# A change to a kernel

A Trainium2 kernel in raw Bass. Each change is traced through the code before it is run; then its result is given, and at the end why.

## The inputs

From the reference program:

~~~python
D_MODEL = 1024
BATCH = 1
SEQ = 256
DEPTH = 1
MEM_LEN = 256
EPS = 1e-5
NEG = -1e30
RET_HEADS = 4
RET_DK = 64
RET_DV = 128
RET_CHUNK = 128
MOBA_HEADS = 8
MOBA_HD = 64
MOBA_BLOCK = 256
MOBA_TOPK = 3
MOBA_QCHUNK = 32
MEM_HEADS = 4
MEM_HD = 128
N_BRANCH = 3
N_EXPERTS = 32
TOP_K = 4
D_FF = D_MODEL
SWIGLU_LIMIT = 7.0
SWIGLU_ALPHA = 1.702
MOE_BLOCK = 256
RET_Q = RET_HEADS * RET_DK
RET_V = RET_HEADS * RET_DV
MOBA_W = MOBA_HEADS * MOBA_HD
MEM_W = MEM_HEADS * MEM_HD
IN_SPLITS = (RET_Q, RET_Q, RET_V, RET_V, MOBA_W, MOBA_W, MOBA_W, MEM_W, N_BRANCH * D_MODEL)
D_IN = sum(IN_SPLITS)
SPLIT_POINTS = tuple(int(v) for v in np.cumsum(IN_SPLITS)[:-1])
kernel_name = "hybrid_retention_moba_memory_moe"
_drawn_inputs = setup_inputs
def setup_inputs(seed: int = 0) -> dict:
    key = jax.random.key(seed)
    ks = jax.random.split(key, 24)
    f32 = jnp.float32
    def nrm(k, shape, fan_in):
        return jax.random.normal(k, shape, f32) * (fan_in ** -0.5)
    def gain(k, shape):
        return 1.0 + 0.02 * jax.random.normal(k, shape, f32)
    L = DEPTH
    return {
        "x": jax.random.normal(ks[0], (BATCH, SEQ, D_MODEL), f32),
        "mem": jax.random.normal(ks[1], (BATCH, MEM_LEN, D_MODEL), f32),
        "g_mix": gain(ks[2], (L, D_MODEL)),
        "w_in": nrm(ks[3], (L, D_MODEL, D_IN), D_MODEL),
        "b_gate": 0.01 * jax.random.normal(ks[4], (L, N_BRANCH * D_MODEL), f32),
        "g_ret_out": gain(ks[5], (L, RET_DV)),
        "g_moba_q": gain(ks[6], (L, MOBA_HD)),
        "g_moba_k": gain(ks[7], (L, MOBA_HD)),
        "g_mem": gain(ks[8], (L, D_MODEL)),
        "w_mem_kv": nrm(ks[9], (L, D_MODEL, 2 * MEM_W), D_MODEL),
        "g_mem_q": gain(ks[10], (L, MEM_HD)),
        "g_mem_k": gain(ks[11], (L, MEM_HD)),
        "w_br_ret": nrm(ks[12], (L, RET_V, D_MODEL), RET_V),
        "w_br_moba": nrm(ks[13], (L, MOBA_W, D_MODEL), MOBA_W),
        "w_br_mem": nrm(ks[14], (L, MEM_W, D_MODEL), MEM_W),
        "w_out": nrm(ks[15], (L, D_MODEL, D_MODEL), D_MODEL),
        "g_ffn": gain(ks[16], (L, D_MODEL)),
        "w_router": nrm(ks[17], (L, D_MODEL, N_EXPERTS), D_MODEL),
        "b_router": 0.01 * jax.random.normal(ks[18], (L, N_EXPERTS), f32),
        "w_mlp1": nrm(ks[19], (L, N_EXPERTS, D_MODEL, 2 * D_FF), D_MODEL),
        "b_mlp1": 0.01 * jax.random.normal(ks[20], (L, N_EXPERTS, 2 * D_FF), f32),
        "w_mlp2": nrm(ks[21], (L, N_EXPERTS, D_FF, D_MODEL), D_FF),
        "b_mlp2": 0.01 * jax.random.normal(ks[22], (L, N_EXPERTS, D_MODEL), f32),
    }
def setup_inputs(seed=0):
    import zlib
    import numpy as np
    out = dict(_drawn_inputs(seed))
    spreads = {}
    factors = {'b_gate': 3.87,
     'g_moba_q': 11.473,
     'g_moba_k': 2.851,
     'g_mem': 4.56,
     'g_mem_q': 2.995,
     'g_mem_k': 2.812,
     'b_mlp1': 21.599,
     'b_mlp2': 24.789,
     'g_ret_out': 5.028,
     'b_router': 3.814,
     'g_ffn': 2.829}
    for name, (base, spread) in spreads.items():
        noise = np.random.default_rng([zlib.crc32(name.encode()), seed]).standard_normal(out[name].shape)
        drawn = base * np.exp(spread * noise) if base else spread * noise
        out[name] = __import__('jax').numpy.asarray(drawn.astype(out[name].dtype))
    for name, factor in factors.items():
        out[name] = (out[name] * factor).astype(out[name].dtype)
    return out
~~~

## The kernel

This version passes the check below. Parts that the changes do not touch are left out, as marked.

~~~python
import concourse.bass as bass
from concourse import mybir
from contextlib import ExitStack
F32 = mybir.dt.float32
F32R = mybir.dt.float32r
I32 = mybir.dt.int32
U32 = mybir.dt.uint32
ALU = mybir.AluOpType
ACT = mybir.ActivationFunctionType
AX = mybir.AxisListType
P = 128
S = 256
TT = S // P
D = 1024
KC = D // P
EPS = 1e-5
RET_H, RET_DK, RET_DV = 4, 64, 128
MOBA_H, MOBA_HD = 8, 64
MEM_H, MEM_HD = 4, 128
NE = 32
TOPK = 4
# ... lines 22 to 28 stand in the diff
GROUPS += [(f"gate{i}", KC) for i in range(6)]
BRANCH_ORDER = [(n, br) for n in range(2) for br in ("moba", "ret", "mem")]
GROUPS += [(f"br_{br}{n}", 4) for n, br in BRANCH_ORDER]
GROUPS += [(f"out{n}", KC) for n in range(2)]
GI = {name: i for i, (name, _) in enumerate(GROUPS)}
# ... lines 34 to 62 left out
def schedule():
# ... lines 64 to 98 left out
    for i, (n, br) in enumerate(BRANCH_ORDER):
# ... lines 100 to 102 left out
        if i == 4:
            steps += tasks(*[("yT", 0, t) for t in tiles])
    steps += [("split", rest.pop(0)), ("group", "out0")] + tasks(*[("yT", 1, t) for t in tiles])
    steps += [("split", rest.pop(0)), ("half", "out0")]
    steps += [("group", "out1")] + tasks(*[("xT", t, 0) for t in tiles])
    steps += [("half", "out1")] + tasks(*[("xT", t, 1) for t in tiles]) + tasks(("pos",))
    assert not rest and sorted(s[1] for s in steps if s[0] == "split") == SPLIT_UNITS
# ... lines 110 to 117 stand in the diff
ROUTE = ["lg0", "lg1", "max0", "max1", "mi0", "mi1", "nv", "if", "oh0", "oh1", "m0", "m1", "posm", "rse", "w4", "ow0", "ow1",
         "g0", "g1", "g3", "n", "off", "offr", "s1", "s2", "s3", "t1", "t2", "u1", "u2", "u3", "si", "sz",
         "posi", "gi", "bsel", "it"]
PARTS = [s[1:] for s in schedule() if s[0] == "task" and (s[1] in ("oT", "yT"))]
RI = {n: i + 1 for i, n in enumerate(ROUTE)}
STEPS = schedule()
TASKS = {s[1:]: n for n, s in enumerate([s for s in STEPS if s[0] == "task"])}
N_TASKS = len(TASKS)
def host_constants():
    import numpy as np
    i = np.arange(P, dtype=np.float64)[:, None]
    t = np.arange(S, dtype=np.float64)[None, :]
    diff = t - i
    decay = np.zeros((P, RET_H, 384))
    for h in range(RET_H):
        lg = np.log1p(-np.exp2(-5.0 - h))
        d = np.where(diff >= 0, np.exp(np.maximum(diff, 0) * lg), 0.0) * RET_DK ** -0.5
        decay[:, h, 0:S] = d
        decay[:, h, S:384] = d[:, 0:P]
    alibi = np.zeros((P, TT, S))
    for tt in range(TT):
        dist = (i + P * tt) - t
        alibi[:, tt, :] = np.where(dist >= 0, -dist, -1e33)
    misc = np.zeros((P, MISC))
    misc[:, 0:P] = np.eye(P)
    misc[:, P:2 * P] = (i < i.T)
    misc[:, 2 * P:3 * P] = 1.0
    misc[:, 3 * P:4 * P] = np.arange(P)[None, :] % SL
    misc[:, 4 * P:4 * P + 32] = np.arange(32)[None, :]
    misc[:, 4 * P + 32] = i[:, 0]
    misc[:, 4 * P + 33:4 * P + 36] = [SL, 2 * SL, 3 * SL]
# ... lines 149 to 154 stand in the diff
    ctx = ExitStack()
    with ctx:
        def sem(name):
            return ctx.enter_context(nc.semaphore(name))
# ... lines 159 to 169 left out
        X = sb("X", [P, TT, D])
        first = ExitStack()
        hTh = sb("hTh", [P, KC, S], F32R, scope=first)
        first.close()
        hT = sb("hT", [P, KC, S])
        first = ExitStack()
        mTl = sb("mTl", [P, KC, S], F32R, scope=first)
        first.close()
        hx = sb("hx", [P, TT, D])
        first = ExitStack()
        mTh = sb("mTh", [P, KC, S], F32R, scope=first)
        first.close()
        mT = sb("mT", [P, KC, S])
        misc = sb("misc", [P, MISC])
        ident, before, ones, slotn = (misc[:, i * P:(i + 1) * P] for i in range(4))
        iota32 = misc[:, 4 * P:4 * P + 32]
# ... lines 186 to 191 stand in the diff
        brt = sb("brt", [P, NE])
        gains = sb("gains", [P, 3 * KC + 5])
        gcol = gains[:, 0:2 * KC]
        fcol = gains[:, 2 * KC:3 * KC]
        qgain = gains[:, 3 * KC:]
        stat = sb("stat", [P, 3, 16 * len(NORMS)])
# ... lines 198 to 200 left out
        lg = sb("lg", [P, TT, NE])
        v8 = sb("v8", [P, TT, 8])
        i8 = sb("i8", [P, TT, 8], U32)
        i8f = sb("i8f", [P, TT, 8])
        nv = sb("nv", [P, TT])
        e4 = sb("e4", [P, TT, 4])
# ... lines 207 to 212 stand in the diff
        tabT = sb("tabT", [NE, 2, S])
        PG = sb("PG", [P, 2, TT, MAX_ITEMS])
        posi, gi = PG[:, 0, :, :], PG[:, 1, :, :]
        posm, G = posi[:, :, 0:NE], gi[:, :, 0:NE]
# ... lines 217 to 219 left out
        qTs = {g: sb(f"qT_{g}", [P, 4, S], scope=mix) for g in Q_GROUPS}
# ... lines 221 to 223 left out
        oTp = {br: [sb(f"oT_{br}{p}", [P, 4, S], F32R, scope=mix) for p in range(2)] for br in ("moba", "ret", "mem")}
# ... lines 225 to 237 left out
        sq = gates[:, 0, 0:D]
# ... lines 239 to 242 left out
        xT = hx[:, :, :].rearrange("p t (k s) -> p (t k) s", s=S)
# ... lines 244 to 260 left out
        SG = sb("SG", [P, TT, SL])
# ... lines 262 to 272 left out
        PS = ctx.enter_context(nc.psum_tensor("PS", [P, 4096], F32))
        banks = [PS[:, i * 512:(i + 1) * 512] for i in range(8)]
        pair = [PS[:, i * 1024:(i + 1) * 1024].rearrange("p (t n) -> p t n", t=TT) for i in range(2)]
# ... lines 276 to 284 left out
        mem_in, const_in, table_in, bcast_in, b1_in, b2_in = (sem(n) for n in ("mem_in", "const_in", "table_in", "bcast_in", "b1_in", "b2_in"))
        unit_used = sem("unit_used")
        task_done = sem("task_done")
# ... lines 288 to 294 left out
        rcp_done = sem("rcp_done")
        sig_done = sem("sig_done")
        y_done = sem("y_done")
# ... lines 298 to 303 stand in the diff
        warm = sem("warm")
        wh_done, wl_done = sem("wh_done"), sem("wl_done")
        hTh_done, hTl_done = sem("hTh_done"), sem("hTl_done")
        part_high = sem("part_high")
        bias_in = [sem(f"bias_in{i}") for i in range(2)]
        rout = sem("rout")
# ... lines 310 to 313 left out
        sg_done = sem("sg_done")
# ... lines 315 to 325 left out
        N_CONST, N_TABLE, N_BCAST = 1, 2, 3
        gains_in = sem("gains_in")
        def sigmoid_gate(act, i):
            act.wait_ge(pair_sem(f"gate{i}"), GI[f"gate{i}"] // 2 + 1)
# ... lines 330 to 332 left out
        def in_sbuf(eng, key):
            n = TASKS[key]
            eng.wait_ge(bank_read[n % 4], n // 4 + 1)
# ... lines 336 to 360 left out
        def _(sp):
# ... lines 362 to 372 left out
            for m, (g, hk) in enumerate(UNITS):
# ... lines 374 to 376 left out
                if m == 0:
                    sp.dma_start(xT[:, 0:4, :], a["xT"][:, 0:4, :]).then_inc(xT_in[0], 16)
                    sp.dma_start(w[:, 0:2, :], mixer_source(g, hk)[:, 0:2, :]).then_inc(first_half, 16)
                    sp.dma_start(w[:, 2:4, :], mixer_source(g, hk)[:, 2:4, :]).then_inc(raw_in[0], 16)
                    sp.dma_start(xT[:, 4:8, :], a["xT"][:, 4:8, :]).then_inc(xT_in[1], 16)
                else:
                    sp.dma_start(w, mixer_source(g, hk)).then_inc(raw_in[m % MIX_RING], 16)
                if m == 2:
                    for t in range(TT):
                        sp.dma_start(X[:, t, :], a["x"][0, t * P:(t + 1) * P, :]).then_inc(x_half[t], 16)
# ... lines 387 to 390 left out
            def mixer_left(slot):
                if slot <= 1:
                    sp.wait_ge(unit_used, UNITS_DONE[GI["out0"] - 1])
# ... lines 394 to 398 left out
                elif slot == 4:
                    sp.wait_ge(y_done, 4)
                    sp.wait_ge(unit_used, max(m for m in SPLIT_UNITS if HI_SLOT[SPLIT_UNITS.index(m)] == MIX_HL) + 1)
# ... lines 402 to 438 left out
            n_items = number_of_items(sp)
# ... lines 440 to 452 left out
            for t in range(TT):
                sp.wait_ge(end_dve, t + 1)
                sp.dma_start(out[0, t * P:(t + 1) * P, 512:D], X[:, t, 512:D]).then_inc(out_dma, 16)
            sp.wait_ge(out_dma, 16 * 4)
        @block.gpsimd
        def _(pool):
            def load_router(pool):
                pool.dma_start(gffn[:, :], a["g_ffn"][0:1, :].to_broadcast([P, D])).then_inc(bcast_in, 16)
                pool.dma_start(brt[:, :], a["b_router"][0:1, :].to_broadcast([P, NE])).then_inc(bcast_in, 16)
                pool.dma_start(wr[:, :, :], a["w_router"][0].rearrange("(k p) e -> p k e", p=P)).then_inc(bcast_in, 16)
            pool.wait_ge(unit_used, 4)
            for i in range(6):
                if i == 2:
                    load_router(pool)
                if i >= 2:
                    pool.wait_ge(pair_sem(f"gate{i - 2}"), GI[f"gate{i - 2}"] // 2 + 1)
                pool.dma_start(bg[:, i % 2, :], a["b_gate"][0:1, 512 * i:512 * i + 512].to_broadcast([P, 512])).then_inc(bias_in[i % 2], 16)
            pool.wait_ge(pair_sem("gate5"), GI["gate5"] // 2 + 1)
            for t in range(TT):
                pool.wait_ge(task_done, TASKS[("oT", "moba", t)] + 1)
            pool.dma_start(b2s, a["b_mlp2"][0]).then_inc(b2_in, 16)
            pool.dma_start(bsel[:, 0:NE], a["misc"][0:64, 4 * P + 64:4 * P + 64 + NE]).then_inc(b2_in, 16)
# ... lines 475 to 481 left out
        def _(act):
            act.dma_start(gains[:, :], a["gains"]).then_inc(gains_in, 16)
            act.dma_start(misc[:, :], a["misc"]).then_inc(const_in, 16)
# ... lines 485 to 500 left out
            def row_squares(name, src):
                i = NORMS.index(name)
                for t in range(TT):
                    if sum(SQUARES[:i]) + t:
                        act.wait_ge(sq_done, sum(SQUARES[:i]) + t)
                    act.activation(sq, src[:, t, :], ACT.Square,
                                   accum_out=stat[:, 0, 16 * i + t:16 * i + t + 1]).then_inc(sq_done, 1)
# ... lines 508 to 510 left out
            def mix_high(m):
# ... lines 512 to 515 left out
                elif k >= SPLIT_3:
                    act.wait_ge(silu_done, 2)
                    act.wait_ge(task_done, TASKS[("pv", MOBA_H - 1)] + 1)
# ... lines 519 to 526 left out
            for step in STEPS:
                if step[0] == "split":
                    mix_high(step[1])
                    if step[1] == SPLIT_UNITS[0]:
                        for t in range(TT):
# ... lines 532 to 534 left out
                            act.activation(sq, X[:, t, :], ACT.Square, accum_out=stat[:, 0, t:t + 1]).then_inc(sq_done, 1)
# ... lines 536 to 538 left out
                elif step[0] == "group":
# ... lines 540 to 547 left out
                    if g in ("mq", "mk", "cq", "ck"):
                        act.wait_ge(unit_used, UNITS_DONE[GI[g]])
                        act.wait_ge(sq_done, sum(SQUARES[:NORMS.index(g)]))
                        act.activation(sq.rearrange("p (t n) -> p t n", t=TT), P2, ACT.Square).then_inc(sq_done, 1)
                        head_roots(g, MOBA_H if g[0] == "m" else MEM_H, MOBA_HD if g[0] == "m" else MEM_HD)
                    elif g in V:
                        act.wait_ge(unit_used, UNITS_DONE[GI[g]])
# ... lines 555 to 560 left out
                    elif g == "gate4":
                        act.wait_ge(pair_sem("rg"), GI["rg"] // 2 + 1)
# ... lines 563 to 568 left out
                else:
                    key = step[1:]
                    kind, b = key[0], bank(key)
                    if kind == "ret_o":
                        hp = key[1]
                        act.wait_ge(task_done, TASKS[key] + 1)
                        act.wait_ge(sq_done, sum(SQUARES[:NORMS.index(f"ret{hp}")]))
                        act.activation(sq[:, 0:512], b, ACT.Square).then_inc(sq_done, 1)
                        roots(f"ret{hp}", 2 * TT, RET_DV)
                    elif kind == "sc":
# ... lines 579 to 581 left out
                        if HEADS[h][0] == "mem" and h >= 4:
                            act.wait_ge(task_done, TASKS[("pT", h - 4)] + 1)
# ... lines 584 to 588 left out
                    elif kind == "pT":
                        h = key[1]
                        n = 384 if HEADS[h][0] == "moba" else 512
                        act.wait_ge(task_done, TASKS[key] + 1)
                        if h >= 4:
                            act.wait_ge(task_done, TASKS[("pv", h - 4)] + 1)
                        act.activation(PT[h % 4][:, 0:n], b[:, 0:n], ACT.Copy).then_inc(read_sem(key), 1)
                    elif kind == "oT":
                        br, t = key[1:]
                        act.wait_ge(task_done, TASKS[key] + 1)
                        act.activation(oTp[br][0][:, :, t * P:(t + 1) * P], b.rearrange("p (c s) -> p c s", s=P), ACT.Copy,
                                       scale=qgain[:, 4:5] if br == "ret" else 1.0).then_inc(part_high, 1)
                    elif kind == "yT":
                        n, t = key[1:]
                        act.wait_ge(task_done, TASKS[key] + 1)
                        act.activation(hTh[:, 4 * n:4 * n + 4, t * P:(t + 1) * P], b.rearrange("p (c s) -> p c s", s=P),
                                       ACT.Copy).then_inc(part_high, 1)
                    elif kind == "xT":
                        t, kk = key[1:]
                        act.wait_ge(task_done, TASKS[key] + 1)
# ... lines 609 to 623 left out
                if step == ("group", "br_moba0"):
                    act.wait_ge(task_done, TASKS[("pv", NH - 1)] + 1)
                    for half in range(2):
                        act.dma_start(b1raw[32 * half:32 * half + 32, :], a["b_mlp1"][0]).then_inc(b1_in, 16)
                if step == ("group", "br_mem1"):
                    load_table(ACT.Sqrt, 1)
                    act.wait_ge(b1_in, 32)
                    act.activation(b1s[0:64, :], b1raw, ACT.Copy).then_inc(b1h, 1)
# ... lines 632 to 638 stand in the diff
                act.activation(R[:, :], banks[3], ACT.Copy).then_inc(rows_act, 1)
            def output_rows(i):
                act.wait_ge(down_used, W2U * (i + 1))
                act.activation(Y[:, :], banks[2], ACT.Copy).then_inc(yc, 1)
            def scatter_matrix(i):
                act.wait_ge(st_pe, i + 1)
                act.activation(ST[:, :], banks[6][:, 0:S], ACT.Copy).then_inc(st_act, 1)
            def activations(j):
                act.wait_ge(tr_pe, j + 1)
                act.activation(AT[:, :, :].rearrange("p (h c) s -> p h c s", h=2),
                               banks[5].rearrange("p (c h s) -> p h c s", h=2, s=SL), ACT.Copy).then_inc(at, 1)
            def body(j):
                later = not isinstance(j, int) or j >= 1
                act.wait_ge(swi, 4 * j + 1)
                act.activation(sig, glu, ACT.Sigmoid, scale=ALPHA).then_inc(sgm, 1)
                gathered_rows(j + 1)
                if later:
                    output_rows(j - 1)
                    scatter_matrix(j - 1)
                activations(j)
# ... lines 659 to 661 left out
            n_items = number_of_items(act)
# ... lines 663 to 668 left out
            act.activation(STL, banks[6], ACT.Copy).then_inc(st_act, 1)
            act.wait_ge(tr_pe, j + 1)
            act.activation(AT2.rearrange("p (h c) s -> p h c s", h=2),
                           banks[1].rearrange("p (c h s) -> p h c s", h=2, s=SL), ACT.Copy).then_inc(at, 1)
            output_rows(j - 1)
            act.wait_ge(down_used, W2U * (j + 1))
            act.activation(Y2, banks[0], ACT.Copy).then_inc(yc, 1)
            for t in range(TT):
                act.wait_ge(sc_pe, 4 * (j - 1) + 2 * t + 1)
                act.activation(X[:, t, 0:512], banks[LAST_BANK[t, 0]], ACT.Copy).then_inc(end_act, 1)
            for t in range(TT):
                act.wait_ge(end_act, t + 1)
                act.dma_start(out[0, t * P:(t + 1) * P, 0:512], X[:, t, 0:512]).then_inc(out_dma, 16)
        @block.vector
        def _(dve):
# ... lines 684 to 686 left out
            def reciprocal_roots(name, count):
                i = NORMS.index(name)
                dve.wait_ge(sd_done, i + 1)
                linked(dve.reciprocal(stat[:, 2, 16 * i:16 * i + count], stat[:, 1, 16 * i:16 * i + count]), rs_done, i + 1)
                return stat[:, 2, 16 * i:16 * i + count]
            def row_roots(name):
                i = NORMS.index(name)
                reciprocal_roots(name, TT)
                sd = stat[:, 1, 16 * i:16 * i + TT]
                dve.scalar_tensor_tensor(eps2[:, TT * i:TT * (i + 1)], sd, EPS, sd, ALU.mult, ALU.mult).then_inc(eps2_done, 1)
            def with_gain(src, k0, k1, c):
# ... lines 698 to 708 stand in the diff
                dve.tensor_tensor(rest[m % MIX_RING][:, :], raw[m % MIX_RING][:, :], mix_high_part(m)[:, :].bitcast(F32), ALU.subtract)\
                    .then_inc(wl_done, 1)
            dve.memset(spare[:, :], 1.0).then_inc(warm, 1)
            dve.memset(warm_tile, 0.0).then_inc(warm, 1)
            dve.wait_ge(gains_in, 16)
            for kk in range(2):
                dve.wait_ge(xT_in[kk], 16)
                with_gain(xT, 4 * kk, 4 * kk + 4, 0)
# ... lines 717 to 719 left out
            for step in STEPS:
# ... lines 721 to 723 left out
                if step[0] in ("group", "half"):
# ... lines 725 to 728 left out
                    if g == "rqk":
                        row_roots("x")
                        dve.wait_ge(unit_used, UNITS_DONE[GI[g]])
# ... lines 732 to 742 left out
                    if g in ("mq", "mk", "cq", "ck"):
# ... lines 744 to 746 left out
                        dve.tensor_reduce(stat[:, 0, 16 * i:16 * i + TT * heads], sq.rearrange("p (g d) -> p g d", d=hd),
                                          AX.X, ALU.add).then_inc(ss_done, 1)
                        r = reciprocal_roots(g, TT * heads)
                        q = Q_GROUPS.index(g)
                        if q >= 2:
                            dve.wait_ge(task_done, TASKS[("qT", Q_GROUPS[q - 2], 1)] + 1)
                        dve.tensor_tensor(tq[q % 2][:, :, :].rearrange("p t (h d) -> p (t h) d", d=hd),
                                          P2.rearrange("p t (h d) -> p (t h) d", d=hd),
                                          r.rearrange("p (g o) -> p g o", o=1).to_broadcast([P, TT * heads, hd]),
                                          ALU.mult).then_inc(free, 1)
                    elif g.startswith("gate"):
                        i = int(g[-1])
                        dve.wait_ge(bias_in[i % 2], 16 * (i // 2 + 1))
                        dve.wait_ge(unit_used, UNITS_DONE[GI[g]])
# ... lines 761 to 765 left out
                        if g == "gate4":
                            dve.wait_ge(sig_done, 1)
                            linked(dve.tensor_tensor(V["rg"][:, :, :], V["rg"][:, :, :], rgs, ALU.mult), silu_done, 1)
                            dve.tensor_tensor(o["ret"][:, :, :], o["ret"][:, :, :], V["rg"][:, :, :], ALU.mult).then_inc(silu_done, 1)
                    elif g.startswith("br_"):
# ... lines 771 to 773 left out
                        half = slice(512 * n, 512 * n + 512)
                        dve.wait_ge(unit_used, UNITS_DONE[GI[g]])
                        dve.wait_ge(sig_done, gate + 2)
                        if br == BRANCH_ORDER[0][1]:
                            dve.tensor_tensor(y[:, :, half], P2, gates[:, :, col:col + 512], ALU.mult).then_inc(free, 1)
                        else:
                            linked(dve.tensor_tensor(tmp[:, :, :], P2, gates[:, :, col:col + 512], ALU.mult), free, GI[g] // 2 + 1)
                            k = 2 * n + (br == BRANCH_ORDER[-1][1]) + 1
                            if k % 2:
                                first = f"br_{BRANCH_ORDER[0][1]}{n}"
                                dve.wait_ge(pair_sem(first), GI[first] // 2 + 1)
                            linked(dve.tensor_tensor(y[:, :, half], y[:, :, half], tmp[:, :, :], ALU.add), y_done, k)
                    elif g.startswith("out"):
                        n = int(g[-1])
                        half = slice(512 * n, 512 * n + 512)
                        rows = {("half", "out0"): [0, 1], ("group", "out1"): [0], ("half", "out1"): [1]}.get(step, [])
                        for t in rows:
                            if n == 1 and t == 0:
                                dve.wait_ge(row0_done, 1)
# ... lines 793 to 798 stand in the diff
                                .then_inc(b1l, 1)
                    continue
                key = step[1:]
# ... lines 802 to 804 left out
                if kind == "qT":
                    g, t = key[1:]
                    dst = qTs[g][:, :, t * P:(t + 1) * P]
                    dve.wait_ge(task_done, TASKS[key] + 1)
                    if g == "rqk":
                        dve.tensor_copy(dst, blocks).then_inc(done, 1)
                    else:
                        c = ("mq", "mk", "cq", "ck").index(g)
                        scale = {"mq": MOBA_HD ** -0.5, "cq": MEM_HD ** -0.5}.get(g, 1.0)
                        dve.tensor_scalar(dst, blocks, qgain[:, c:c + 1], scale, ALU.mult, ALU.mult).then_inc(done, 1)
                elif kind == "ret_s":
                    h = key[1]
                    dve.wait_ge(task_done, TASKS[key] + 1)
# ... lines 818 to 820 left out
                    if h >= 2:
                        dve.wait_ge(task_done, TASKS[("ret_o", h // 2 - 1)] + 1)
                    dve.tensor_tensor(retS[h % 2], b[:, 0:384], decay[:, 384 * h:384 * h + 384], ALU.mult).then_inc(done, 1)
                elif kind == "ret_o":
# ... lines 825 to 827 left out
                    dve.tensor_reduce(stat[:, 0, 16 * i:16 * i + 4], sq[:, 0:512].rearrange("p (g d) -> p g d", d=RET_DV),
                                      AX.X, ALU.add).then_inc(ss_done, 1)
                    r = reciprocal_roots(f"ret{hp}", 4)
                    dve.tensor_tensor(o["ret"][:, :, 256 * hp:256 * hp + 256].rearrange("p t (h d) -> p t h d", d=RET_DV),
                                      b.rearrange("p (t h d) -> p t h d", t=TT, d=RET_DV),
                                      r.rearrange("p (t h o) -> p t h o", t=TT, o=1).to_broadcast([P, TT, 2, RET_DV]),
                                      ALU.mult).then_inc(done, 1)
                elif kind == "sc":
# ... lines 836 to 838 left out
                    dve.wait_ge(task_done, TASKS[key] + 1)
                    src = b
                    if moba:
                        if h >= 4:
                            dve.wait_ge(task_done, TASKS[("pT", h - 4)] + 1)
# ... lines 844 to 849 left out
                    dve.tensor_scalar(smx[:, 1, cols], smx[:, 0, cols], -1.0, None, ALU.mult).then_inc(max_done, 1)
                    dve.wait_ge(exp_done, 2 * h + 2)
                    dve.reciprocal(smx[:, 3, cols], smx[:, 2, cols]).then_inc(rcp_done if moba else done, 1)
                elif kind == "pv":
# ... lines 854 to 856 left out
                    dve.wait_ge(task_done, TASKS[key] + 1)
# ... lines 858 to 861 left out
                    dve.tensor_tensor(o[br][:, :, hh * hd:(hh + 1) * hd],
                                      b[:, 0:TT * hd].rearrange("p (t d) -> p t d", d=hd),
                                      smx[:, 3, 2 * h:2 * h + 2].rearrange("p (t o) -> p t o", o=1).to_broadcast([P, TT, hd]),
                                      ALU.mult).then_inc(done, 1)
                elif kind in ("oT", "yT"):
                    t = key[2]
                    dve.wait_ge(part_high, PARTS.index(key) + 1)
# ... lines 869 to 873 left out
                    if key[1] == "ret":
                        dve.scalar_tensor_tensor(low_part, blocks, qgain[:, 4:5], high_part.bitcast(F32), ALU.mult, ALU.subtract)\
# ... lines 876 to 878 left out
                elif kind == "xT":
                    t, kk = key[1:]
                    if t == 1:
                        dve.wait_ge(task_done, TASKS[key] + 1)
# ... lines 883 to 902 stand in the diff
                        dve.max(v8[:, t, :], lg[:, t, :]).then_inc(rout, 1)
                    dve.wait_ge(rout, RI["max1"])
                    for t in range(TT):
                        dve.max_index(i8[:, t, :], v8[:, t, :], lg[:, t, :]).then_inc(rout, 1)
                    dve.tensor_scalar(nv[:, :], v8[:, :, 0], -1.0, None, ALU.mult).then_inc(rout, 1)
                    dve.wait_ge(rout, RI["mi1"])
                    linked(dve.tensor_copy(i8f[:, :, :], i8[:, :, :]), rout, RI["if"])
                    for t in range(TT):
                        dve.tensor_tensor(oh[:, t, :, :], iota32.rearrange("p (o e) -> p o e", o=1).to_broadcast([P, 4, NE]),
                                          i8f[:, t, 0:4].rearrange("p (k o) -> p k o", o=1).to_broadcast([P, 4, NE]),
                                          ALU.is_equal).then_inc(rout, 1)
# ... lines 914 to 919 stand in the diff
                    in_sbuf(dve, key)
                    dve.tensor_scalar(posm, posm, -1.0, None, ALU.add).then_inc(rout, 1)
                    dve.wait_ge(rout, RI["posm"])
# ... lines 923 to 927 left out
                    linked(dve.tensor_tensor(e4[:, :, :], e4[:, :, :],
                                             se[:, TT:2 * TT].rearrange("p (t o) -> p t o", o=1).to_broadcast([P, TT, 4]), ALU.mult),
                           rout, RI["w4"])
                    for t in range(TT):
                        dve.tensor_tensor(ohw[:, t, :, :], oh[:, t, :, :],
                                          e4[:, t, :].rearrange("p (k o) -> p k o", o=1).to_broadcast([P, 4, NE]),
                                          ALU.mult).then_inc(rout, 1)
                    dve.wait_ge(rout, RI["ow1"])
                    for t in range(TT):
                        dve.tensor_reduce(G[:, t, :], ohw[:, t, :, :].rearrange("p k e -> p e k"), AX.X, ALU.add).then_inc(rout, 1)
            def scatter_matrix(i, matrix):
                for t in range(TT):
                    dve.tensor_scalar(matrix[:, t, :], slotn, posi[:, t, bass.ds(i, 1)], gi[:, t, bass.ds(i, 1)],
                                      ALU.is_equal, ALU.mult).then_inc(ss_mat, 1)
            def gathered(i):
                dve.wait_ge(xt_pe, i + 1)
                dve.tensor_copy(XG[:, :, :].rearrange("p (h c) s -> p h c s", h=2),
                                banks[4].rearrange("p (c h s) -> p h c s", h=2, s=SL)).then_inc(xg, 1)
# ... lines 946 to 950 left out
            def late_task(key):
                kind, b, done = key[0], late_bank(key), late_read[LATE.index(key) % 2]
                if kind == "cnt":
                    dve.wait_ge(late_done, LATE.index(key) + 1)
                    dve.tensor_copy(rt[:, 0:1], b[0:NE, 0:1]).then_inc(done, 1)
                    late_in_sbuf(dve, key)
                    dve.wait_ge(rout, RI["g1"])
                    linked(dve.tensor_scalar(rt[:, 1:4], thresholds[0:NE, :], rt[:, 0:1], None, ALU.is_lt), rout, RI["g3"])
                    linked(dve.tensor_reduce(rt[:, 4:5], rt[:, 1:4], AX.X, ALU.add), rout, RI["n"])
                elif kind == "tabT":
                    dve.wait_ge(late_done, LATE.index(key) + 1)
                    dve.tensor_copy(tabT[:, :, :], b[0:NE, :].rearrange("p (a s) -> p a s", a=2)).then_inc(done, 1)
                elif kind == "off":
                    dve.wait_ge(late_done, LATE.index(key) + 1)
                    linked(dve.tensor_copy(rt[:, 5:6], b[0:NE, 0:1]), rout, RI["off"])
                    dve.tensor_copy(items[0:1, MAX_ITEMS:MAX_ITEMS + 1], b[0:1, 2:3]).then_inc(done, 1)
                    linked(dve.tensor_scalar(rt[:, 6:9], iota32[0:NE, 0:3], rt[:, 5:6], None, ALU.add), rout, RI["offr"])
                    sel = [rt[:, 16 + 16 * r:32 + 16 * r] for r in range(3)]
                    for r in range(3):
                        dve.tensor_scalar(sel[r], iota32[0:NE, 0:16], rt[:, 6 + r:7 + r], rt[:, 1 + r:2 + r], ALU.is_equal, ALU.mult)\
                            .then_inc(rout, 1)
                    dve.wait_ge(rout, RI["s3"])
                    linked(dve.tensor_tensor(selw[:, 0, NE:], sel[0], sel[1], ALU.add), rout, RI["t1"])
                    linked(dve.tensor_tensor(selw[:, 0, NE:], selw[:, 0, NE:], sel[2], ALU.add), rout, RI["t2"])
                    linked(dve.scalar_tensor_tensor(selw[:, 1, NE:], sel[1], 2.0, sel[0], ALU.mult, ALU.add), rout, RI["u1"])
                    linked(dve.scalar_tensor_tensor(selw[:, 1, NE:], sel[2], 3.0, selw[:, 1, NE:], ALU.mult, ALU.add), rout, RI["u2"])
                    dve.tensor_scalar(selw[:, 1, NE:], selw[:, 1, NE:], -float(SL), None, ALU.mult).then_inc(rout, 1)
                    dve.tensor_copy(selw[:, 0, 0:NE], ident[0:NE, 0:NE]).then_inc(rout, 1)
                    dve.memset(selw[:, 1, 0:NE], 0.0).then_inc(rout, 1)
                elif kind == "tab":
                    dve.wait_ge(late_done, LATE.index(key) + 1)
                    m = MAX_ITEMS - NE
                    dve.tensor_copy(posi[:, :, NE:], b[:, 0:2 * m].rearrange("p (t j) -> p t j", t=TT)).then_inc(rout, 1)
                    dve.tensor_copy(gi[:, :, NE:], b[:, 2 * m:4 * m].rearrange("p (t j) -> p t j", t=TT)).then_inc(rout, 1)
                    dve.tensor_copy(bsel[:, NE:], b[0:64, 4 * m:5 * m]).then_inc(rout, 1)
                    dve.tensor_copy(items[0:1, 0:NE], iota32[0:1, :]).then_inc(rout, 1)
                    dve.tensor_copy(items[0:1, NE:MAX_ITEMS], b[0:1, 5 * m:6 * m]).then_inc(done, 1)
                elif kind == "b2":
                    t, n = key[1:]
                    dve.wait_ge(late_done, LATE.index(key) + 1)
# ... lines 991 to 1002 stand in the diff
                gather_matrix(j + 1)
                gated_unit(j)
                for key in [] if looped else LATE_DVE.get((j, END), []):
                    late_task(key)
                gathered(j + 1)
            def gated_unit(j):
# ... lines 1009 to 1012 left out
                dve.scalar_tensor_tensor(lin, lin, 1.0, glu, ALU.add, ALU.mult).then_inc(swi, 1)
                dve.wait_ge(swi, 4 * j + 3)
                dve.wait_ge(sgm, j + 1)
                dve.tensor_tensor(act_t, lin, sig, ALU.mult).then_inc(swi, 1)
            late_task(("cnt",))
# ... lines 1018 to 1028 stand in the diff
                add(j - 2, q)
            dve.wait_ge(up_used, W1U * j + 1)
            scatter_matrix(j - 1, SS)
            scatter_matrix(j, SS2)
            gated_unit(j)
            for t in range(TT):
                dve.wait_ge(sc_pe, 4 * (j - 1) + 2 * t + 2)
                dve.tensor_tensor(X[:, t, 512:D], X[:, t, 512:D], banks[LAST_BANK[t, 1]], ALU.add).then_inc(end_dve, 1)
        @block.tensor
        def _(pe):
            def keep_warm(count):
                for _ in range(count):
                    pe.transpose(pair[GI["out1"] % 2][:, 0, 0:P], ident, ident)
# ... lines 1042 to 1045 left out
            for step in STEPS:
                if step[0] == "split":
                    continue
                if step[0] in ("group", "half"):
# ... lines 1050 to 1071 left out
                    for t, hk in order:
# ... lines 1073 to 1080 left out
                        elif t == 0:
                            pe.wait_ge(wl_done, SPLIT_UNITS.index(m) + 1)
# ... lines 1083 to 1112 left out
                if kind == "qT":
                    g, t = key[1:]
                    pe.wait_ge(pair_sem(g), GI[g] // 2 + 1)
# ... lines 1116 to 1124 left out
                elif kind == "ret_o":
                    hp = key[1]
                    pe.wait_ge(pair_sem("rv"), GI["rv"] // 2 + 1)
# ... lines 1128 to 1152 left out
                elif kind == "pv":
# ... lines 1154 to 1157 left out
                    pe.wait_ge(pair_sem(vg), GI[vg] // 2 + 1)
# ... lines 1159 to 1163 left out
                elif kind == "oT":
# ... lines 1165 to 1167 left out
                    else:
                        for h in range(NH):
                            if HEADS[h][0] == br:
                                in_sbuf(pe, ("pv", h))
                    mm = transposes(lambda c: o[br][:, t, c * P:(c + 1) * P])
                elif kind == "yT":
# ... lines 1174 to 1176 left out
                elif kind == "xT":
                    t, kk = key[1:]
                    pe.wait_ge(x2_done, TT * kk + t + 1)
                    mm = transposes(lambda c: X[:, t, (4 * kk + c) * P:(4 * kk + c + 1) * P])
                elif kind == "pos":
                    pe.wait_ge(rout, RI["m1"])
                    pe.matmul(b[:, 0:NE], before, MG[:, 0, :], start=True, stop=True)
# ... lines 1184 to 1202 stand in the diff
                    pe.wait_ge(late_read[n % 2], n // 2)
                if kind == "cnt":
                    for t in range(TT):
                        mm = pe.matmul(b[0:NE, 0:1], MG[:, t, :], ones[:, 0:1], start=(t == 0), stop=(t == 1))
                elif kind == "tabT":
                    pe.wait_ge(rout, RI["g1"])
                    for t in range(TT):
                        pe.transpose(b[0:NE, t * P:(t + 1) * P], posm[:, t, :], ident)
                        mm = pe.transpose(b[0:NE, S + t * P:S + (t + 1) * P], G[:, t, :], ident)
                elif kind == "off":
                    pe.wait_ge(rout, RI["n"])
                    pe.matmul(b[0:NE, 0:1], before[0:NE, 0:NE], rt[:, 4:5], start=True, stop=True)
                    mm = pe.matmul(b[0:1, 2:3], ones[0:NE, 0:1], rt[:, 4:5], start=True, stop=True)
                elif kind == "tab":
                    pe.wait_ge(rout, RI["sz"])
                    late_in_sbuf(pe, ("tabT",))
                    m = MAX_ITEMS - NE
                    for t in range(TT):
                        rows = slice(t * P, (t + 1) * P)
                        pe.matmul(b[:, t * m:(t + 1) * m], tabT[:, 0, rows], selw[:, 0, NE:], start=True, stop=False)
                        pe.matmul(b[:, t * m:(t + 1) * m], ones[0:NE, :], selw[:, 1, NE:], start=False, stop=True)
                        pe.matmul(b[:, (2 + t) * m:(3 + t) * m], tabT[:, 1, rows], selw[:, 0, NE:], start=True, stop=True)
                    pe.matmul(b[0:64, 4 * m:5 * m], twice, selw[:, 0, NE:], start=True, stop=True)
                    mm = pe.matmul(b[0:1, 5 * m:6 * m], iotap[0:NE, :], selw[:, 0, NE:], start=True, stop=True)
                elif kind == "b2":
                    t, nn = key[1:]
                    pe.wait_ge(b2_in, 32)
                    mm = pe.matmul(b, tabT[:, 1, t * P:(t + 1) * P], b2s[:, nn * 512:nn * 512 + 512], start=True, stop=True)
                mm.then_inc(late_done, 1)
            def gather(i):
                pe.wait_ge(sg_done, 3 * (i + 1))
# ... lines 1234 to 1281 left out
            def scatter(i):
                pe.wait_ge(yc, i + 1)
                pe.wait_ge(st_act, i + 1)
                for t in range(TT):
                    for n in range(2):
                        rows = slice(n * SL, (n + 1) * SL)
                        pe.matmul(scatter_bank(t, n), ST[rows, t * P:(t + 1) * P], Y[rows, :], start=True, stop=True).then_inc(sc_pe, 1)
            def body(j):
                looped = not isinstance(j, int) or j >= 2
                later = looped or j >= 1
                pe.wait_ge(xg, j + 1)
                for u in range(W1U):
                    up(j, u)
                    for key in [] if looped else LATE_PE.get((j, u), []):
                        late_task(key)
# ... lines 1297 to 1306 stand in the diff
                    pe.wait_ge(at, j)
                    for v in range(W2U):
                        down(j - 1, v)
                    scatter_transposes(j - 1)
                token_transposes(j + 1)
                act_transposes(j, banks[5])
# ... lines 1313 to 1319 stand in the diff
            keep_warm(6)
            gather(0)
            token_transposes(0)
            pe.wait_ge(b1h, 1)
# ... lines 1324 to 1331 stand in the diff
            with pe.Fori(LOOPED, n_items - 1) as j:
                body(j)
            j = n_items - 1
            pe.wait_ge(xg, j + 1)
            for u in range(W1U):
# ... lines 1337 to 1340 left out
                if u in (1, 2):
                    t = u - 1
                    pe.matmul(banks[LAST_BANK[t, 0]], ident, X[:, t, 0:512], start=True, stop=False)
# ... lines 1344 to 1397 left out
~~~

## The check

Each version is built for the chip and then run in the instruction-level simulator with its race detector on. The run must end, and the outputs must be finite and agree with the reference within bounds. A version can fail by a data race, a semaphore race, a deadlock, NaN or inf, wrong values, a read of memory that it has not written, or a refusal by the build. The simulator fills memory that was never written with NaN and refuses most reads of bytes that still belong to an earlier tile. The race detector takes semaphore waits and drains, with what follows from them, as order. Queue order serves between TensorE's matmuls and transposes, except in the row-tile case below; on another engine it does not order a compute instruction's write after an earlier compute instruction's read, whatever the distance. It also counts as data races, when nothing orders them, two engines on one PSUM bank and 32-partition quadrant, reads included; two matmuls from different row tiles of one tiling mode into one bank and quadrant; and two Pool instructions in which different Q7 cores both read or both write the same 16 partitions, the cores being counted from each operand's start partition. A wait on an engine's compute instruction covers its earlier compute instructions. Most reads of SBUF or PSUM bytes last written under another tensor's name are refused, padding included.

## Change 1, to the kernel above

~~~diff
--- before.py
+++ after.py
@@ -22,7 +22,7 @@
 FF2 = 2 * D
 LIMIT, ALPHA = 7.0, 1.702
 SL = 64
-MISC = 4 * P + 128
+MISC = 4 * P + 160
 MAX_ITEMS = NE + (S * TOPK) // SL
 G_COLS = 512
 GROUPS = [("rqk", KC), ("mq", KC), ("mk", KC), ("cq", KC), ("ck", KC), ("cv", KC), ("rv", KC), ("mv", KC), ("rg", KC)]
@@ -110,8 +110,9 @@
     return steps
 LATE = [("cnt",), ("off",), ("tabT",), ("tab",)] + [("b2", t, n) for t in range(TT) for n in range(2)]
 END = IU
-LATE_PE = {(0, 1): [("tab",)], (0, END): LATE[4:6], (1, 0): [LATE[6]], (1, 1): [LATE[7]]}
-LATE_DVE = {(0, 0): [("tab",)], (0, END): LATE[4:6], (1, 0): LATE[6:8]}
+LATE_END = 3
+LATE_PE = {(0, 0): LATE[1:3], (LATE_END, END): LATE[3:]}
+LATE_DVE = {(LATE_END, END): LATE[3:]}
 NORMS = ["x", "mem", "mq", "mk", "cq", "ck", "ret0", "ret1", "x2"]
 SQUARES = [2, 2, 1, 1, 1, 1, 1, 1, 4]
 SUMS = [0, 0, 1, 1, 1, 1, 1, 1, 1]
@@ -149,6 +150,8 @@
     misc[:, 4 * P + 36] = EPS
     misc[0:NE, 4 * P + 64:4 * P + 128] = np.concatenate([np.eye(NE), np.eye(NE)], 1)
     misc[NE:2 * NE, 4 * P + 64:4 * P + 96] = np.eye(NE)
+    for g in range(4):
+        misc[NE * g:NE * (g + 1), 4 * P + 128:4 * P + 160] = np.eye(NE)
     f = np.float32
     return decay.reshape(P, -1).astype(f), alibi.reshape(P, -1).astype(f), misc.astype(f)
 def build(nc, a, out):
@@ -186,6 +189,7 @@
         iotap = misc[:, 4 * P + 32:4 * P + 33]
         thresholds = misc[:, 4 * P + 33:4 * P + 36]
         eps = misc[:, 4 * P + 36:4 * P + 37]
+        fold = misc[:, 4 * P + 128:4 * P + 160]
         twice = misc[0:NE, 4 * P + 64:4 * P + 128]
         gffn = sb("gffn", [P, D])
         wr = sb("wr", [P, KC, NE])
@@ -207,6 +211,7 @@
         se = sb("se", [P, 2 * TT])
         oh = sb("oh", [P, TT, 4, NE])
         ohw = sb("ohw", [P, TT, 4, NE])
+        parts_lg = ohw[:, :, :, :].rearrange("p t k e -> p (t k e)")
         MG = sb("MG", [P, TT, NE])
         rt = sb("rt", [NE, 96])
         selw = sb("selw", [NE, 2, MAX_ITEMS])
@@ -298,6 +303,7 @@
         x2_done = sem("x2_done")
         silu_done = sem("silu_done")
         xt_done = sem("xt_done")
+        lg_parts, lg_copied = sem("lg_parts"), sem("lg_copied")
         row0_done, logits_done = sem("row0_done"), sem("logits_done")
         late_done = sem("late_done")
         late_read = [sem(f"late_read{i}") for i in range(2)]
@@ -632,7 +638,7 @@
                 for n, t in {("half", "out0"): [(0, 0), (0, 1)], ("group", "out1"): [(1, 0)], ("half", "out1"): [(1, 1)]}.get(step, []):
                     act.wait_ge(x2_done, TT * n + t + 1)
                     act.wait_ge(sq_done, sum(SQUARES[:-1]) + TT * n + t)
-                    act.activation(y[:, t, 512 * n:512 * n + 512], X[:, t, 512 * n:512 * n + 512], ACT.Square,
+                    act.activation(sq[:, 0:512], X[:, t, 512 * n:512 * n + 512], ACT.Square,
                                    accum_out=stat[:, 1, 8 + TT * n + t:9 + TT * n + t]).then_inc(sq_done, 1)
             def gathered_rows(i):
                 act.wait_ge(ga_pe, i + 1)
@@ -698,11 +704,18 @@
                 dve.tensor_tensor(hTf[:, k0:k1, :], src[:, k0:k1, :],
                                   gcol[:, c + k0:c + k1].rearrange("p (c o) -> p c o", o=1).to_broadcast([P, k1 - k0, S]),
                                   ALU.mult).then_inc(hTf_done, 1)
+            rx2 = stat[:, 2, 16 * NORMS.index("x2"):16 * NORMS.index("x2") + TT]
             def gather_matrix(i):
                 for t in range(TT):
-                    dve.tensor_scalar(SG[:, t, :], slotn[:, 0:SL], posi[:, t, bass.ds(i, 1)], None, ALU.is_equal).then_inc(sg_done, 1)
+                    dve.tensor_scalar(SG[:, t, :], slotn[:, 0:SL], posi[:, t, bass.ds(i, 1)], rx2[:, t:t + 1],
+                                      ALU.is_equal, ALU.mult).then_inc(sg_done, 1)
                 dve.tensor_scalar(BL[0:64, 0:4:3, :], ones[0:64, 0:2 * SL].rearrange("p (a s) -> p a s", a=2), bsel[:, bass.ds(i, 1)],
                                   None, ALU.mult).then_inc(sg_done, 1)
+            def token_rows(t, n):
+                half = slice(512 * n, 512 * n + 512)
+                dve.wait_ge(x2_done, TT * n + t + 1)
+                dve.wait_ge(task_done, TASKS[("yT", 1, TT - 1)] + 1)
+                dve.tensor_tensor(hx[:, t, half], X[:, t, half], gffn[:, half], ALU.mult).then_inc(xt_done, 1)
             def mix_low(m):
                 k = SPLIT_UNITS.index(m)
                 dve.wait_ge(wh_done, k + 1)
@@ -793,6 +806,8 @@
                             else:
                                 dve.wait_ge(unit_used, UNITS_DONE[GI[g]])
                             dve.tensor_tensor(X[:, t, half], X[:, t, half], P2[:, t, :], ALU.add).then_inc(x2_done, 1)
+                            if n == 0:
+                                token_rows(t, n)
                         if step == ("half", "out0"):
                             dve.wait_ge(b1h, 1)
                             dve.tensor_tensor(b1s[32:64, :], b1raw[32:64, :], b1s[32:64, :].bitcast(F32), ALU.subtract)\
@@ -883,20 +898,22 @@
                         dve.tensor_tensor(mT[:, 4 * kk:4 * kk + 4, P:S], blocks,
                                           fcol[:, 4 * kk:4 * kk + 4].rearrange("p (c o) -> p c o", o=1).to_broadcast([P, 4, P]),
                                           ALU.mult).then_inc(done, 1)
+                    if (t, kk) == (1, 0):
+                        dve.wait_ge(bcast_in, 16 * N_BCAST)
+                        token_rows(0, 1)
                     if (t, kk) == (1, 1):
+                        dve.wait_ge(lg_parts, 1)
+                        dve.tensor_copy(parts_lg, banks[2][:, 0:S]).then_inc(lg_copied, 1)
                         dve.wait_ge(sq_done, sum(SQUARES))
                         i = NORMS.index("x2")
                         dve.tensor_tensor(stat[:, 0, 16 * i:16 * i + TT], stat[:, 1, 8:8 + TT], stat[:, 1, 10:10 + TT], ALU.add)\
                             .then_inc(ss_done, 1)
-                        r = reciprocal_roots("x2", TT)
-                        for i in range(TT):
-                            dve.scalar_tensor_tensor(hx[:, i, :], X[:, i, :], r[:, i:i + 1], gffn[:, :], ALU.mult, ALU.mult)\
-                                .then_inc(xt_done, 1)
+                        reciprocal_roots("x2", TT)
                 elif kind == "pos":
                     r = stat[:, 2, 16 * NORMS.index("x2"):]
+                    dve.wait_ge(logits_done, 1)
                     for t in range(TT):
-                        dve.wait_ge(logits_done, t + 1)
-                        dve.scalar_tensor_tensor(lg[:, t, :], pair[GI["out0"] % 2][:, t, 0:NE], r[:, t:t + 1], brt[:, :],
+                        dve.scalar_tensor_tensor(lg[:, t, :], banks[3][:, t * NE:(t + 1) * NE], r[:, t:t + 1], brt[:, :],
                                                  ALU.mult, ALU.add).then_inc(rout, 1)
                     dve.wait_ge(rout, RI["lg1"])
                     for t in range(TT):
@@ -914,6 +931,7 @@
                     dve.wait_ge(rout, RI["oh1"])
                     for t in range(TT):
                         dve.tensor_reduce(MG[:, t, :], oh[:, t, :, :].rearrange("p k e -> p e k"), AX.X, ALU.add).then_inc(rout, 1)
+                    token_rows(1, 1)
                     dve.wait_ge(task_done, TASKS[key] + 1)
                     dve.scalar_tensor_tensor(posm, b[:, 0:TT * NE].rearrange("p (t e) -> p t e", t=TT), 1.0,
                                              MG[:, :, :], ALU.add, ALU.mult).then_inc(done, 1)
@@ -991,12 +1009,9 @@
                     dve.tensor_tensor(X[:, t, 512 * n:512 * n + 512], X[:, t, 512 * n:512 * n + 512], b, ALU.add).then_inc(done, 1)
             def body(j):
                 looped = not isinstance(j, int)
-                if looped:
+                if looped or j >= 2:
                     for q in range(4):
                         add(j - 2, q)
-                else:
-                    for key in LATE_DVE.get((j, 0), []):
-                        late_task(key)
                 dve.wait_ge(up_used, W1U * j + 1)
                 if looped or j >= 1:
                     scatter_matrix(j - 1, SS)
@@ -1018,11 +1033,11 @@
             gathered(0)
             late_task(("off",))
             late_task(("tabT",))
-            body(0)
+            for j in range(LATE_END + 1):
+                body(j)
             dve.wait_ge(rout, RI["bsel"])
-            body(1)
             n_items = number_of_items(dve)
-            with dve.Fori(2, n_items - 1) as j:
+            with dve.Fori(LATE_END + 1, n_items - 1) as j:
                 body(j)
             j = n_items - 1
             for q in range(4):
@@ -1184,19 +1199,24 @@
                     pe.matmul(b[:, NE:2 * NE], ones, MG[:, 0, :], start=True, stop=False)
                     mm = pe.matmul(b[:, NE:2 * NE], before, MG[:, 1, :], start=False, stop=True)
                 mm.then_inc(task_done, 1)
-                if key == ("xT", TT - 1, 1):
-                    for kk in range(2):
+                if key[0] == "xT" and key[2] == 1:
+                    kk = key[1]
+                    for t in range(TT):
+                        in_sbuf(pe, ("xT", t, kk))
+                    if kk == 0:
+                        pe.wait_ge(bcast_in, 16 * N_BCAST)
+                        pe.wait_ge(x2_done, TT)
+                    for g in range(4):
+                        mm = pe.matmul(banks[2][g * NE:(g + 1) * NE, 0:S], wr[:, 4 * kk + g, :], mT[:, 4 * kk + g, :],
+                                       start=(kk == 0), stop=(kk == 1))
+                    if kk == 1:
+                        mm.then_inc(lg_parts, 1)
+                        pe.wait_ge(lg_copied, 1)
                         for t in range(TT):
-                            in_sbuf(pe, ("xT", t, kk))
-                            if kk == 0 and t == 0:
-                                pe.wait_ge(bcast_in, 16 * N_BCAST)
-                                pe.wait_ge(x2_done, TT)
-                            for k in range(4 * kk, 4 * kk + 4):
-                                lm = pe.matmul(pair[GI["out0"] % 2][:, t, 0:NE], mT[:, k, t * P:(t + 1) * P], wr[:, k, :],
-                                               start=(k == 0), stop=(k == KC - 1))
-                            if kk == 1:
-                                lm.then_inc(logits_done, 1)
-                    keep_warm(28)
+                            mm = pe.matmul(banks[3][:, t * NE:(t + 1) * NE], parts_lg[:, t * P:(t + 1) * P], fold,
+                                           start=True, stop=True)
+                        mm.then_inc(logits_done, 1)
+                        keep_warm(14)
             def late_task(key):
                 kind, b, n = key[0], late_bank(key), LATE.index(key)
                 if n >= 2:
@@ -1297,10 +1317,10 @@
                 if looped:
                     pe.wait_ge(sc_add, 4 * (j - 1))
                 gather(j + 1)
-                if not looped:
+                if isinstance(j, int):
                     for key in LATE_PE.get((j, END), []):
                         late_task(key)
-                    if j == 1:
+                    if j == LATE_END:
                         for key in LATE[-2:]:
                             late_in_sbuf(pe, key)
                 if later:
@@ -1313,7 +1333,7 @@
                 biases(j + 1)
                 if later:
                     scatter(j - 1)
-            pe.wait_ge(xt_done, TT)
+            pe.wait_ge(xt_done, 2 * TT)
             for n in range(N_TASKS - 4, N_TASKS):
                 pe.wait_ge(bank_read[n % 4], n // 4 + 1)
             late_task(("cnt",))
@@ -1324,8 +1344,6 @@
             pe.wait_ge(b1l, 1)
             pe.wait_ge(zeroed, 2)
             biases(0)
-            late_task(("off",))
-            late_task(("tabT",))
             for j in range(LOOPED):
                 body(j)
             n_items = number_of_items(pe)
~~~

### Trace

1. The diff, in order.
 - `MISC` grows by 32 columns. `LATE_END = 3`; `LATE_PE` and `LATE_DVE` are rebuilt.
 - `fold` is four stacked identities in the new `misc` columns. `parts_lg` is a view of `ohw`. Semaphores `lg_parts` and `lg_copied` are new.
 - ACT's squares for x2 go to `sq[:, 0:512]` instead of `y`.
 - `gather_matrix` multiplies by `rx2`. `token_rows` writes `hx` from `X` and `gffn`, in four pieces.
 - DVE calls `token_rows` after out0 and in xT(1,0) and pos, and copies `banks[2]` to `parts_lg`.
 - Logits become four column tiles in bank 2, then a fold into bank 3.
 - DVE runs bodies 0 to 3 unrolled. PE moves the late tasks and waits for `xt_done` at 4.

2. Constants. `misc` ends at 4P+160, and `fold` reads 4P+128 to 4P+160. The host loop fills rows 32g to 32g+31 with `np.eye(NE)`. The earlier views lie lower. The DMA of all of `misc` writes the new columns under the same name. This closes.

3. Logits. `GROUPS` holds 9+6+6 entries before out0, so GI is 21 for out0 and 22 for out1. out0 uses banks 2 and 3; out1 uses 0 and 1. After task xT(0,1), `kk = key[1]` is 0; after xT(1,1) it is 1. PE waits for the mT quarters of each kk, and at kk=0 for `x2_done` at 2, which covers the DVE reads of banks 2 and 3. For g=0..3 the output is partitions 32g to 32g+31, 256 fp32 columns, so 1 KiB of a bank. Could one start clear another tile's sum? The Trainium skill's PSUM page limits the clear to the bank times the written quadrants, so each g has its own region. All use K=128, so no row tiles differ. Sum over g and kk covers k=0..7. Closed.

4. Fold. Only the last matmul increments `lg_parts`; the skill's TensorE page says matmuls complete in order. DVE waits for `lg_parts` at 1, copies 256 columns into `ohw` (2·4·32 = 256), and increments `lg_copied`; PE waits for that. `parts_lg.T @ fold` gives tokens by experts in bank 3, at columns 0..31 and 32..63. The second start clears bits, not data. DVE reads after `logits_done` at 1, which only the last fold increments. `ohw` is overwritten in pos after that wait, so PE's read is ordered. `keep_warm` writes bank 0, whose out1 reads are covered by `x2_done`.

5. Is there a cycle? For xT(1,1) DVE does the mT product with `done` before it waits for `lg_parts`. PE needs only that and ACT's copies. None is found.

6. `rx2` in `gather_matrix`: both scalars are fp32 `[P, 1]`. `reciprocal_roots` is `linked` through `rs_done`, long before `gather_matrix(0)`. Scaling rows in SG by r equals the old r inside hx. The value is right.

7. Late tasks. PE body(0) runs `off` and `tabT` after `up(0,0)`; DVE waits for them after `gathered(0)`, which is what PE's `xg` wait needs. No cycle. At j=3, PE first waits for `sc_add` at 4·2 = 8. DVE's `add(0,q)` in body 2 and `add(1,q)` in body 3 make 8 before the late tasks. So scatters 0 and 1 have been read, and the b2 adds to X follow through `late_done`. `late_in_sbuf` of the last two keys precedes `scatter(2)`. PE's loop start `LOOPED` is defined in lines left out, but PE's own `j >= 2` for integers points to more than two unrolled trips. SP's prefetch lines are left out too.

8. `xt_done`: calls (0,0), (1,0), (0,1), (1,1) make 4 = 2·TT. `token_rows` waits for task yT(1,1), after which PE no longer reads `y`; that fits a `y` sharing storage with `hx`, a line left out.

9. `gffn` in the first `token_rows`. At step ("half","out0") the two n=0 calls read `gffn[:, 0:512]`. Their waits are `x2_done` and `task_done`. Pool loads `gffn` with `bcast_in`. The added `dve.wait_ge(bcast_in, 16 * N_BCAST)` stands only at xT(1,0), three steps later. PE's wait for `bcast_in` also comes later, after xT(0,1). Does an earlier line order it? DVE waits for `bias_in`, whose later DMAs follow `gffn` on the Pool queue, but the skill's DMA page says completion is not FIFO per issuing engine. The earlier version read `gffn` at xT(1,1) with no printed DVE wait either, so a left-out line may cover it. On the printed lines this read is unordered with the load.

10. Squares into `sq`. `sq = gates[:, 0, 0:D]`. The last planned reader of the gates was br_mem1, whose end is `y_done` at 4. ACT now writes `gates[:, 0, 0:512]` after `x2_done` 1 to 4, which is after `y_done` 4. Is the storage still the gates'? SP's `mixer_left` has `elif slot == 4: sp.wait_ge(y_done, 4)` before loading an expert weight into reused mixer space. A wait for `y_done` fits storage last read by DVE in the br steps, namely `gates` or `tmp`. Nothing in that branch waits for `sq_done`. If slot 4 covers the start of `gates`, SP's DMA and ACT's squares write the same bytes unordered. The placement lines are left out; the old use of `y` as scratch fits gates already being released.

11. ACT's write against DVE's gate reads is ordered, since `x2_done` comes later on DVE than those reads.

12. Weighing. The logits, late-task and semaphore counts close. Two places stay open, both with one outcome: `gffn` read before its visible wait, and scratch moved into `gates`, which `y_done` may already have released. Either would be reported as unordered accesses. Left-out lines could close both, so a pass remains possible; the forecast is a data race.

Verdict before the run: it fails with a data race (chance of passing: 42 in 100).

### Result

The version passed the check. It also gave the right result on a Trainium2 chip.

## Why change 1 passed

A near version failed with a data race:

~~~text
PsumBankConflict: PSUM bank conflict (core 0): DVE READ(PS) and the earlier PE WRITE(PS) both use PSUM bank 3, partitions 0-31, and nothing orders them: the earlier instruction is PE instruction #1166 and engine DVE is only synchronized with PE instructions through #1165.
Prior Instruction I-3352 :  PE Matmult out=[dt.float32@PS_set+1568:[[4096, 128], [1, 32]]] in=[dt.float32@misc_set+640:[[672, 128], [1, 32]], dt.float32@ohw_set+128:[[256, 128], [1, 128]]] start_tensor_calc=True stop_tensor_calc=True tile_size=(128, 128) tile_position=(0, 0)  update:S[logits_done]++1
[cut]
~~~

From that version to this one:

~~~diff
--- before.py
+++ after.py
@@ -912,6 +912,6 @@
                 elif kind == "pos":
                     r = stat[:, 2, 16 * NORMS.index("x2"):]
+                    dve.wait_ge(logits_done, 1)
                     for t in range(TT):
-                        dve.wait_ge(logits_done, t + 1)
                         dve.scalar_tensor_tensor(lg[:, t, :], banks[3][:, t * NE:(t + 1) * NE], r[:, t:t + 1], brt[:, :],
                                                  ALU.mult, ALU.add).then_inc(rout, 1)
@@ -1214,6 +1214,7 @@
                         pe.wait_ge(lg_copied, 1)
                         for t in range(TT):
-                            pe.matmul(banks[3][:, t * NE:(t + 1) * NE], parts_lg[:, t * P:(t + 1) * P], fold, start=True, stop=True)\
-                                .then_inc(logits_done, 1)
+                            mm = pe.matmul(banks[3][:, t * NE:(t + 1) * NE], parts_lg[:, t * P:(t + 1) * P], fold,
+                                           start=True, stop=True)
+                        mm.then_inc(logits_done, 1)
                         keep_warm(14)
             def late_task(key):
~~~

The fold writes both token halves into one bank: `banks[3][:, t * NE:(t + 1) * NE]` for t = 0 and 1, all 128 partitions. DVE then reads the same bank. The place that could most easily break is a DVE read of the t=0 columns while the t=1 matmul still writes. The line that keeps it right is `dve.wait_ge(logits_done, 1)` before the loop, together with the single `mm.then_inc(logits_done, 1)` after PE's loop: the count reaches 1 only when the second matmul is done, and that wait covers the first.

The near version incremented after each matmul and waited `t + 1` inside the DVE loop. Its message shows that: DVE is synchronized through #1165, while #1166 is the matmul reading `ohw_set+128`, the t=1 half, writing bank 3. The columns are disjoint, but the rule is per bank and 32-partition quadrant; the check states it, and the Trainium skill's PSUM page says disjoint columns still collide. In the kernel before the change, `pair[GI["out0"] % 2][:, t, 0:NE]` placed t=0 and t=1 in different banks, 2 and 3, so waiting `t + 1` was enough there.

The trace in hindsight. Step 12 went wrong: it forecast a race from steps 9 and 10, both resting on suspected orderings that the printed lines did not establish as broken. Step 10 supposed that slot 4 might cover the start of `gates`; no printed line places it there. Step 9 quoted the `bcast_in` wait at xT(1,0) and took the two earlier `token_rows` calls as unordered, though by its own account the earlier kernel read `gffn` with no printed DVE wait of its own. It also took "not FIFO per issuing engine" from a paragraph about HWDGE; DMAs from the Pool queue are SWDGE, where all 16 engines post to the semaphore, so that sentence did not show the `bias_in` wait to be too weak. The passing run reports neither race, so the version has no such fault in the simulator.

Step 4 held the deciding place and closed it correctly: "DVE reads after `logits_done` at 1, which only the last fold increments." Step 4 named bank 3 for both halves but did not say that the earlier kernel kept them in two banks, nor that sharing one bank is the reason the single increment matters. The old `t + 1` wait in the diff, beside the move from `pair` to `banks[3]`, showed that risk. Step 7's count of 8 for `sc_add` agrees with the code.

To carry over. When a change moves results from two PSUM banks into column ranges of one bank, check that the reader on another engine waits for the last write into that bank, not for its own columns.
